# A change to a kernel

A Trainium2 kernel in Tile. Each change is traced through the code before it is run; then its result is given, and at the end why.

## The inputs

From the reference program:

~~~python
D_MODEL = 1024
BATCH = 1
SEQ = 512
DEPTH = 2
CTX_LEN = 256
GRID_W = 64
HEAD_DIM = 64
A_Q_HEADS = 6
A_KV_HEADS = 2
F_GROUPS = 4
F_GROUP_CH = 64
C_Q_HEADS = 6
C_KV_HEADS = 2
WINDOW = 128
Q_BLOCK = 128
ROPE_THETA = 10000.0
AXIS_ROT = HEAD_DIM // 2
D_FF = -(-8 * D_MODEL // (3 * 256)) * 256
NORM_EPS = 1e-6
NEG_INF = -1e30
Q_A_W = A_Q_HEADS * HEAD_DIM
KV_A_W = A_KV_HEADS * HEAD_DIM
F_W = F_GROUPS * F_GROUP_CH
Q_C_W = C_Q_HEADS * HEAD_DIM
KV_C_W = C_KV_HEADS * HEAD_DIM
IN_WIDTH = Q_A_W + 2 * KV_A_W + F_W + Q_C_W + 2 * KV_C_W
MIX_WIDTH = Q_A_W + F_W + Q_C_W
kernel_name = 'hybrid_dit_global_fourier_window_heads'
_drawn_inputs = setup_inputs
def setup_inputs(seed: int = 0) -> dict:
    key = jax.random.key(seed)
    ks = jax.random.split(key, 18)
    n = jax.random.normal
    f32 = jnp.float32
    return {
        'x': n(ks[0], (BATCH, SEQ, D_MODEL), f32),
        'c': n(ks[1], (BATCH, D_MODEL), f32),
        'ctx': n(ks[2], (BATCH, CTX_LEN, D_MODEL), f32),
        'c_ctx': n(ks[3], (D_MODEL,), f32),
        'w_ada': 0.02 * n(ks[4], (DEPTH, D_MODEL, 6 * D_MODEL), f32),
        'b_ada': 0.01 * n(ks[5], (DEPTH, 6 * D_MODEL), f32),
        'g_mix': 1.0 + 0.05 * n(ks[6], (DEPTH, D_MODEL), f32),
        'g_ffn': 1.0 + 0.05 * n(ks[7], (DEPTH, D_MODEL), f32),
        'w_in': n(ks[8], (DEPTH, D_MODEL, IN_WIDTH), f32) * D_MODEL ** -0.5,
        'q_norm': 1.0 + 0.05 * n(ks[9], (DEPTH, HEAD_DIM), f32),
        'k_norm': 1.0 + 0.05 * n(ks[10], (DEPTH, HEAD_DIM), f32),
        'sink': 0.5 * n(ks[11], (DEPTH, C_Q_HEADS), f32),
        'w_out': n(ks[12], (DEPTH, MIX_WIDTH, D_MODEL), f32) * MIX_WIDTH ** -0.5,
        'w_gate': n(ks[13], (DEPTH, D_MODEL, D_FF), f32) * D_MODEL ** -0.5,
        'w_up': n(ks[14], (DEPTH, D_MODEL, D_FF), f32) * D_MODEL ** -0.5,
        'w_down': n(ks[15], (DEPTH, D_FF, D_MODEL), f32) * D_FF ** -0.5,
        'g_final': 1.0 + 0.05 * n(ks[16], (D_MODEL,), f32),
    }
def setup_inputs(seed=0):
    import zlib
    import numpy as np
    out = dict(_drawn_inputs(seed))
    spreads = {}
    factors = {'b_ada': 3.653, 'g_mix': 4.863, 'q_norm': 8.0, 'k_norm': 8.0, 'sink': 8.0}
    for name, (base, spread) in spreads.items():
        noise = np.random.default_rng([zlib.crc32(name.encode()), seed]).standard_normal(out[name].shape)
        drawn = base * np.exp(spread * noise) if base else spread * noise
        out[name] = __import__('jax').numpy.asarray(drawn.astype(out[name].dtype))
    for name, factor in factors.items():
        out[name] = (out[name] * factor).astype(out[name].dtype)
    return out
~~~

## The kernel

This version passes the check below. Parts that the changes do not touch are left out, as marked.

~~~python
import math
from contextlib import ExitStack
import concourse.bass as bass
import concourse.tile as tile
from concourse import mybir
from concourse.masks import make_identity
from concourse._compat import with_exitstack
F32 = mybir.dt.float32
F32R = mybir.dt.float32r
BF16 = mybir.dt.bfloat16
AF = mybir.ActivationFunctionType
ALU = mybir.AluOpType
# ... lines 13 to 15 left out
P = 128
D = 1024
KB = D // P
SX = 512
SC = 256
T = SX + SC
TBX = SX // P
TBC = SC // P
TB = T // P
HD = 64
DFF = 2816
FB = DFF // P
DEPTH = 2
EPS = 1e-6
NEG = -1e30
XR = (0, SX)
CR = (SX, T)
C_COS, C_SIN, C_MLO, C_MHI, C_BDC, C_BDS = 0, 256, 512, 640, 768, 896
NCST = 1024
class Builder:
# ... lines 36 to 40 left out
        self.sm = pool(name="sm", bufs=4)
        self.wp = pool(name="wp", bufs=2)
# ... lines 43 to 46 left out
    def nm(self, s):
        self.n += 1
        return f"{s}_{self.n}"
    def const(self, shape, name, dt=F32):
        return self.cp.tile(shape, dt, name=name, tag=name)
    def lg(self):
        return self.lgp.tile([P, 2, 512], F32, name=self.nm("lg"), tag="lg")
    def mm(self):
        return self.mmp.tile([P, 512], F32, name=self.nm("mm"), tag="mm")
    def small(self, w, tag):
        return self.sm.tile([P, w], F32, name=self.nm(tag), tag=tag)
    def mm3(self, out, pairs):
        n = len(pairs)
        for i, (lh, ll, rh, rl) in enumerate(pairs):
            self.nc.tensor.matmul(out, lh, rh, start=(i == 0), stop=False)
            self.nc.tensor.matmul(out, lh, rl, start=False, stop=False)
            self.nc.tensor.matmul(out, ll, rh, start=False, stop=(i == n - 1))
    def split(self, hi, lo, src):
# ... lines 65 to 73 stand in the diff
        hs = []
        krow = src.rearrange("(k p) w -> p k w", p=P)
        step = min(nk, (2048 // w) // per * per)
        for k0 in range(0, nk, step):
            kn = min(step, nk - k0)
            r = self.raw()
            rv = r[:, 0 : kn * w].rearrange("p (k w) -> p k w", w=w)
            self.nc.sync.dma_start(rv, krow[:, k0 : k0 + kn, :])
            for s in range(0, kn, per):
                h, l = self.whl()
                n = min(per, kn - s)
                self.split(h[:, 0 : n * w], l[:, 0 : n * w], r[:, s * w : (s + n) * w])
                for j in range(n):
                    hs.append((h[:, j * w : (j + 1) * w], l[:, j * w : (j + 1) * w]))
        return hs
    def load_pair(self, src):
        r = self.raw()
        rv = r.rearrange("p (k w) -> p k w", w=256)
        self.nc.sync.dma_start(rv, src.rearrange("(k p) w -> p k w", p=P))
        return rv
    def pair_half(self, rv, j):
        h, l = self.whl()
        hv = h.rearrange("p (k w) -> p k w", w=P)
        lv = l.rearrange("p (k w) -> p k w", w=P)
        self.split(hv, lv, rv[:, :, j * P : (j + 1) * P])
        return hv, lv
    def setup(self):
        nc, a = self.nc, self.a
        self.ident = self.const([P, P], "ident")
        make_identity(nc, self.ident)
        self.identb = self.const([P, P], "identb", BF16)
# ... lines 105 to 113 left out
        self.mlo = self.const([P, P], "mlo", BF16)
        self.mhi = self.const([P, P], "mhi", BF16)
        self.bd = []
        with self.tc.tile_pool(name="su", bufs=1, reuse_waits="tile") as sp:
# ... lines 118 to 147 left out
        self.bada = [vt1[:, 48 * l : 48 * (l + 1)] for l in range(DEPTH)]
        self.gmix = [vt1[:, 96 + 8 * l : 104 + 8 * l] for l in range(DEPTH)]
        self.gffn = [vt1[:, 112 + 8 * l : 120 + 8 * l] for l in range(DEPTH)]
        self.ada = [self.const([P, 48, 2], f"ada{l}") for l in range(DEPTH)]
        self.smod = [[self.const([P, 8, 2], f"smod{l}{i}") for i in range(2)] for l in range(DEPTH)]
        self.xsc = self.dp.tile([P, KB, T], F32, name="xsc", tag="xsc")
    def layer_consts(self, l):
# ... lines 155 to 164 left out
        for i in range(2):
# ... lines 166 to 168 left out
            nc.gpsimd.tensor_tensor(c, self.cos, gb.to_broadcast([P, TBX, HD]), op=ALU.mult)
            nc.gpsimd.tensor_tensor(
                s[:, :, 0:32], self.sin[:, :, 0:32], gb[:, :, 32:64].to_broadcast([P, TBX, 32]), op=ALU.mult
            )
            nc.gpsimd.tensor_tensor(
                s[:, :, 32:64], self.sin[:, :, 32:64], gb[:, :, 0:32].to_broadcast([P, TBX, 32]), op=ALU.mult
# ... lines 175 to 209 stand in the diff
        self.nc.vector.scalar_tensor_tensor(
            self.smod[l][i], sc, 1.0, g.unsqueeze(2).to_broadcast([P, 8, 2]), op0=ALU.add, op1=ALU.mult
        )
    def sh(self, l, i, k, s):
        return self.ada[l][:, 24 * i + k, s : s + 1]
    def gt(self, l, i, k, s):
        return self.ada[l][:, 24 * i + 16 + k, s : s + 1]
    def sc(self, l, i, k, s):
        return self.smod[l][i][:, k, s : s + 1]
    def act(self):
        hi = [self.ap.tile([P, T], F32R, name=self.nm("ahi"), tag=f"ahi{k}") for k in range(KB)]
        lo = [self.ap.tile([P, T], F32R, name=self.nm("alo"), tag=f"alo{k}") for k in range(KB)]
        return hi, lo
    def rstd(self, ss, w, scale):
        ms = self.small(8, "ms")
        self.nc.vector.tensor_scalar(ms[:, 0:w], ss, scale, EPS, op0=ALU.mult, op1=ALU.add)
        r = self.small(8, "rs")
        self.nc.gpsimd.tensor_tensor(r[:, 0:w], ms[:, 0:w], self.mhalf[:, 0:w], op=ALU.pow)
# ... lines 228 to 270 stand in the diff
        if first:
            nc.scalar.square(acc[:, r0:r1], src[:, r0:r1])
            return
        sq = self.fp.tile([P, SX], F32, name=self.nm("sq"), tag="sq", bufs=2)
        nc.scalar.square(sq[:, 0 : r1 - r0], src[:, r0:r1])
        nc.vector.tensor_add(acc[:, r0:r1], acc[:, r0:r1], sq[:, 0 : r1 - r0])
    def stat_bc(self, acc, rng):
        nc = self.nc
        r0, r1 = rng
        n = (r1 - r0) // P
        ps = self.mm()
        for t in range(n):
# ... lines 283 to 289 stand in the diff
            self.ident.unsqueeze(1).to_broadcast([P, n, P]),
            r[:, 0:n].unsqueeze(2).to_broadcast([P, n, P]),
            op=ALU.mult,
        )
        bc = self.mm()
# ... lines 295 to 298 left out
    def norm_h(self, hi, lo, xt, bc, rng, l, i, s):
        nc = self.nc
        r0, r1 = rng
        w = r1 - r0
        for k in range(KB):
            shf = self.sh(l, i, k, s)
            hf = self.fp.tile([P, SX], F32, name=self.nm("hf"), tag="hf", bufs=2)
            nc.vector.scalar_tensor_tensor(
                hf[:, 0:w], xt[k][:, r0:r1], self.sc(l, i, k, s), bc, op0=ALU.mult, op1=ALU.mult
            )
            nc.scalar.activation(hi[k][:, r0:r1], hf[:, 0:w], AF.Identity, bias=shf)
# ... lines 310 to 319 stand in the diff
        for kd in "ac":
# ... lines 321 to 369 stand in the diff
        for kv in range(2):
            src = ps[64 * kv : 64 * kv + 64, 0:w]
            for half in range(2):
                nc.scalar.copy(K1[64 * half : 64 * half + 64, kv, r], src)
            nc.vector.tensor_sub(
                K2[64 * kv : 64 * kv + 64, r], src, K1[64 * kv : 64 * kv + 64, kv, r]
            )
# ... lines 377 to 390 stand in the diff
            ps.rearrange("p (h d) -> p h d", d=HD),
            r[:, 0:nh].unsqueeze(2).to_broadcast([P, nh, HD]),
            op=ALU.mult,
        )
# ... lines 395 to 416 stand in the diff
            else:
                nc.gpsimd.tensor_tensor(
                    out, y, self.g[:, i].unsqueeze(1).to_broadcast([P, nh, HD]), op=ALU.mult
# ... lines 420 to 426 stand in the diff
            else:
                nc.scalar.copy(out, src)
        if kind in ("ka", "kc"):
            V = self.V[kind[1]]
# ... lines 431 to 444 stand in the diff
        n = r1 - r0
# ... lines 446 to 470 stand in the diff
        n = (r1 - r0) // P
        t0 = r0 // P
        c0 = (0 if kd == "a" else 384) + pair * P
        ps = self.mm()
        for t in range(n):
            nc.tensor.transpose(ps[:, t * P : (t + 1) * P], self.Q[:, t0 + t, c0 : c0 + P], self.ident)
        out = []
        for j in range(2):
            h = 2 * pair + j
            kv = h // 3
# ... lines 481 to 595 stand in the diff
        full = l < DEPTH - 1
        w = self.a["w_out"][l]
        xt = [self.fp.tile([P, T], F32, name=self.nm("xt"), tag=f"x{k}", bufs=1) for k in range(KB)]
        e = T if full else SX
        for d in range(KB):
            nc.sync.dma_start(xt[d][:, 0:e], self.xsc[:, d, 0:e])
        acc = self.fp.tile([P, T], F32, name=self.nm("acc"), tag="acc", bufs=1)
        bcs = {}
        def one(d, wt, rng, s):
            r0, r1 = rng
            ps = self.mm()[:, 0 : r1 - r0]
            wh, wl = wt
# ... lines 608 to 613 left out
        for dp in range(KB // 2):
            rv = self.load_pair(w[:, dp * 256 : (dp + 1) * 256])
            for j in range(2):
# ... lines 617 to 619 left out
                if full:
                    if d < KB - 3:
                        one(d, wt, CR, 1)
                    else:
                        late.append((d, wt))
# ... lines 625 to 655 stand in the diff
                for k in range(KB):
                    for j in range(2):
                        for i in range(2):
                            o, (wh, wl) = lgs[j][:, i], ws[j][i]
# ... lines 660 to 683 stand in the diff
                    ps = self.mm()[:, 0 : r1 - r0]
                    ds = slice(d * P, (d + 1) * P)
                    self.mm3(
                        ps,
                        [
# ... lines 689 to 691 left out
                    )
                    nc.vector.scalar_tensor_tensor(
                        xt[d][:, r0:r1], ps, self.gt(l, 1, d, s), xt[d][:, r0:r1], op0=ALU.mult, op1=ALU.add
                    )
                    if p == npc - 1:
# ... lines 697 to 714 stand in the diff
                y = self.fp.tile([P, T], F32, name=self.nm("yf"), tag="u", bufs=8)
                nc.vector.scalar_tensor_tensor(
                    y[:, 0:SX], xt[d][:, 0:SX], self.gfin[:, d : d + 1], bc, op0=ALU.mult, op1=ALU.mult
                )
                ys.append(y)
            for tb in range(TBX):
                ps = self.mm()
                for j in range(4):
                    nc.tensor.transpose(ps[:, j * P : (j + 1) * P], ys[j][:, tb * P : (tb + 1) * P], self.ident)
# ... lines 724 to 755 stand in the diff
]
_OUTS = [((1, 512, 1024), "float32")]
_CONSTS = ["cst", "dcx", "dsx", "dcc", "dsc"]
@with_exitstack
def hybrid_dit_kernel(ctx: ExitStack, tc: tile.TileContext, *args):
    Builder(tc, ctx, dict(zip(_INS + _CONSTS + ["out"], args))).build()
def _constants():
# ... lines 763 to 765 left out
    rows = SX // 64
    row = np.repeat(np.arange(rows, dtype=f32), 64)
    col = np.tile(np.arange(64, dtype=f32), rows)
# ... lines 769 to 774 left out
    mlo = np.where(i[None, :] >= i[:, None], 0.0, NEG)
    mhi = np.where(i[None, :] <= i[:, None], 0.0, NEG)
    def dft(n):
# ... lines 778 to 788 left out
def kernel(**inputs):
# ... lines 790 to 797 left out
    for name, a in given.items():
        a = _np.ascontiguousarray(a)
        arrays[f"in_{name}_dram"] = a
        args.append(nc.dram_tensor(f"in_{name}_dram", a.shape, _mybir.dt.from_np(a.dtype), kind="ExternalInput").ap())
    for i, (shape, dtype) in enumerate(_OUTS):
        dt = _mybir.dt.from_np(_np.dtype(dtype))
        args.append(nc.dram_tensor(f"out_{i}_dram", shape, dt, kind="ExternalOutput").ap())
# ... lines 805 to 809 left out
~~~

## The check

Each version is built for the chip and then run in the instruction-level simulator with its race detector on. The run must end, and the outputs must be finite and agree with the reference within bounds. A version can fail by a data race, a semaphore race, a deadlock, NaN or inf, wrong values, a read of memory that it has not written, or a refusal by the build. The simulator fills memory that was never written with NaN and refuses most reads of bytes that still belong to an earlier tile. Tile gives a tile its slot at its first write; tiles of one tag take their slots in the order in which the code first writes them, while other ready work may be reordered; a deadlock over slots is found when the kernel is built. The race detector takes semaphore waits and drains, with what follows from them, as order. Queue order serves between TensorE's matmuls and transposes, except in the row-tile case below; on another engine it does not order a compute instruction's write after an earlier compute instruction's read, whatever the distance. It also counts as data races, when nothing orders them, two engines on one PSUM bank and 32-partition quadrant, reads included; two matmuls from different row tiles of one tiling mode into one bank and quadrant; and two Pool instructions in which different Q7 cores both read or both write the same 16 partitions, the cores being counted from each operand's start partition. A wait on an engine's compute instruction covers its earlier compute instructions. Most reads of SBUF or PSUM bytes last written under another tensor's name are refused, padding included.

## Change 1, to the kernel above

~~~diff
--- before.py
+++ after.py
@@ -65,9 +65,9 @@
         self.nc.scalar.copy(hi, src)
         self.nc.vector.tensor_sub(lo, src, hi)
     def whl(self, w=1024):
-        h = self.wp.tile([P, 1024], F32R, name=self.nm("wh"), tag="wh", bufs=6)
-        l = self.wp.tile([P, 1024], F32R, name=self.nm("wl"), tag="wl", bufs=6)
-        return h, l
+        return self.slot(F32R), self.slot(F32R)
+    def slot(self, dt):
+        return self.wp.tile([P, 1024], dt, name=self.nm("w"), tag="w", bufs=12)
     def raw(self):
         return self.wp.tile([P, 2048], F32, name=self.nm("raw"), tag="raw", bufs=2)
     def load_cols(self, src, nk, w, per):
@@ -175,35 +175,39 @@
             )
             self.gc.append(c)
             self.gs.append(s)
-    def adaln(self, l, g):
-        nc = self.nc
-        ps = self.mm()
+    def adaln(self, l, g, raw=None):
+        nc = self.nc
         w = self.a["w_ada"][l]
-        for k in range(KB):
-            r = self.raw()
+        st = {}
+        def step(k):
+            if k == 0:
+                st["ps"] = self.mm()
+            r = (raw or self.raw)()
             nc.sync.dma_start(r, w[k * P : (k + 1) * P, g * 2048 : (g + 1) * 2048])
             for j in range(4):
                 nc.tensor.matmul(
-                    ps[32 * j : 32 * j + 32, :],
+                    st["ps"][32 * j : 32 * j + 32, :],
                     self.ct[:, k, :],
                     r[:, j * 512 : (j + 1) * 512],
                     start=(k == 0),
                     stop=(k == KB - 1),
                     tile_position=(0, 32 * j),
                 )
-        sb = self.sm.tile([P, 512], F32, name=self.nm("asb"), tag="asb", bufs=1)
-        nc.scalar.copy(sb, ps)
-        pt = self.mm()
-        for cb in range(4):
-            nc.tensor.transpose(pt[:, cb * P : (cb + 1) * P], sb[:, cb * P : (cb + 1) * P], self.ident)
-        dst = self.ada[l][:, 16 * g : 16 * (g + 1), :].rearrange("p (j c) s -> p j c s", c=4)
-        src = pt.rearrange("p (c j s) -> p j c s", c=4, s=32)[:, :, :, 0:2]
-        b = self.bada[l][:, 16 * g : 16 * (g + 1)].rearrange("p (j c) -> p j c", c=4)
-        nc.vector.tensor_tensor(dst, src, b.unsqueeze(3).to_broadcast([P, 4, 4, 2]), op=ALU.add)
-        if g == 0:
-            self.mod(l, 0)
-        if g == 2:
-            self.mod(l, 1)
+        def last():
+            sb = self.sm.tile([P, 512], F32, name=self.nm("asb"), tag="asb", bufs=1)
+            nc.scalar.copy(sb, st["ps"])
+            pt = self.mm()
+            for cb in range(4):
+                nc.tensor.transpose(pt[:, cb * P : (cb + 1) * P], sb[:, cb * P : (cb + 1) * P], self.ident)
+            dst = self.ada[l][:, 16 * g : 16 * (g + 1), :].rearrange("p (j c) s -> p j c s", c=4)
+            src = pt.rearrange("p (c j s) -> p j c s", c=4, s=32)[:, :, :, 0:2]
+            b = self.bada[l][:, 16 * g : 16 * (g + 1)].rearrange("p (j c) -> p j c", c=4)
+            nc.vector.tensor_tensor(dst, src, b.unsqueeze(3).to_broadcast([P, 4, 4, 2]), op=ALU.add)
+            if g == 0:
+                self.mod(l, 0)
+            if g == 2:
+                self.mod(l, 1)
+        return [lambda k=k: step(k) for k in range(KB)] + [last]
     def mod(self, l, i):
         g = (self.gmix if i == 0 else self.gffn)[l]
         sc = self.ada[l][:, 24 * i + 8 : 24 * i + 16, :]
@@ -228,43 +232,45 @@
         return r
     def first_norm(self):
         nc, a = self.nc, self.a
-        xnt = [self.ip.tile([P, T], F32, name=self.nm("xnt"), tag=f"xnt{k}") for k in range(KB)]
+        ip = self.fp = self.ip
+        xt = [ip.tile([P, T], F32, name=self.nm("xt"), tag=f"xt{k}") for k in range(KB)]
         hi, lo = self.act()
-        for s, (src, (r0, r1), ntb) in enumerate(((a["x"][0], XR, TBX), (a["ctx"][0], CR, TBC))):
-            xs, xns = [], []
-            for tb in range(ntb):
-                xt = self.ip.tile([P, D], F32, name=self.nm("xin"), tag="xin", bufs=4)
-                nc.sync.dma_start(xt, src[tb * P : (tb + 1) * P, :])
-                sq = self.ip.tile([P, D], F32, name=self.nm("isq"), tag="isq", bufs=1)
-                ss = self.small(1, "iss")
-                nc.scalar.activation(sq, xt, AF.Square, accum_out=ss)
-                r = self.rstd(ss, 1, 1.0 / D)
-                xn = self.ip.tile([P, D], F32, name=self.nm("xn"), tag="xn", bufs=4)
-                nc.vector.tensor_scalar(xn, xt, r[:, 0:1], None, op0=ALU.mult)
-                xs.append(xt)
-                xns.append(xn)
-            w = r1 - r0
+        raw = lambda: ip.tile([P, 2048], F32, name=self.nm("ra"), tag="ra", bufs=3)
+        steps = self.adaln(0, 0, raw)
+        def load(src, rng, first):
+            r0, r1 = rng
+            n = (r1 - r0) // P
+            ms = self.small(8, "ims")
+            xs = []
+            for t in range(n):
+                xi = ip.tile([P, D], F32, name=self.nm("xin"), tag="xin", bufs=4)
+                nc.sync.dma_start(xi, src[t * P : (t + 1) * P, :])
+                sq = ip.tile([P, D], F32, name=self.nm("isq"), tag="isq", bufs=1)
+                nc.scalar.activation(sq, xi, AF.Square, accum_out=ms[:, t : t + 1])
+                xs.append(xi)
+            for f in first:
+                f()
             for k in range(KB):
                 ps = self.mm()
-                for tb in range(ntb):
-                    nc.tensor.transpose(ps[:, tb * P : (tb + 1) * P], xs[tb][:, k * P : (k + 1) * P], self.ident)
-                xe = self.ip.tile([P, SX], F32, name=self.nm("xe"), tag="xe", bufs=3)
-                nc.scalar.copy(xe[:, 0:w], ps[:, 0:w])
-                nc.scalar.dma_start(self.xsc[:, k, r0:r1], xe[:, 0:w])
-                ps = self.mm()
-                for tb in range(ntb):
-                    nc.tensor.transpose(ps[:, tb * P : (tb + 1) * P], xns[tb][:, k * P : (k + 1) * P], self.ident)
-                nc.vector.tensor_copy(xnt[k][:, r0:r1], ps[:, 0:w])
-        self.adaln(0, 0)
-        for s, (r0, r1) in enumerate((XR, CR)):
-            w = r1 - r0
-            for k in range(KB):
-                scl, shf = self.sc(0, 0, k, s), self.sh(0, 0, k, s)
-                nc.scalar.activation(hi[k][:, r0:r1], xnt[k][:, r0:r1], AF.Identity, bias=shf, scale=scl)
-                hf = self.ip.tile([P, SX], F32, name=self.nm("hf"), tag="hf", bufs=2)
-                nc.vector.tensor_scalar(hf[:, 0:w], xnt[k][:, r0:r1], scl, shf, op0=ALU.mult, op1=ALU.add)
-                nc.vector.tensor_sub(lo[k][:, r0:r1], hf[:, 0:w], hi[k][:, r0:r1])
-        return hi, lo
+                for t in range(n):
+                    nc.tensor.transpose(ps[:, t * P : (t + 1) * P], xs[t][:, k * P : (k + 1) * P], self.ident)
+                if k % 2:
+                    nc.scalar.copy(xt[k][:, r0:r1], ps[:, 0 : r1 - r0])
+                else:
+                    nc.vector.tensor_copy(xt[k][:, r0:r1], ps[:, 0 : r1 - r0])
+                nc.sync.dma_start(self.xsc[:, k, r0:r1], xt[k][:, r0:r1])
+            return self.bc(ms[:, 0:n], n)
+        bx = load(a["x"][0], XR, steps[0:3])
+        for f in steps[3:6]:
+            f()
+        ws = self.qkv_weights(0, 0)
+        for f in steps[6:]:
+            f()
+        self.norm_h(hi, lo, xt, bx, XR, 0, 0, 0)
+        outs = self.qkv_first(hi, lo, ws)
+        bc = load(a["ctx"][0], CR, ())
+        self.norm_h(hi, lo, xt, bc, CR, 0, 0, 1)
+        return hi, lo, ws, outs
     def stat_add(self, acc, src, rng, first):
         nc = self.nc
         r0, r1 = rng
@@ -283,7 +289,10 @@
             nc.tensor.matmul(
                 ps[:, t : t + 1], acc[:, r0 + t * P : r0 + (t + 1) * P], self.ones[:, 0:1], start=True, stop=True
             )
-        r = self.rstd(ps[:, 0:n], n, 1.0 / D)
+        return self.bc(ps[:, 0:n], n)
+    def bc(self, ss, n):
+        nc = self.nc
+        r = self.rstd(ss, n, 1.0 / D)
         dg = self.fp.tile([P, 4, P], F32, name=self.nm("dg"), tag="dg", bufs=1)
         nc.vector.tensor_tensor(
             dg[:, 0:n],
@@ -310,10 +319,32 @@
             nc.vector.scalar_tensor_tensor(
                 lo[k][:, r0:r1], hf[:, 0:w], shf, hi[k][:, r0:r1], op0=ALU.add, op1=ALU.subtract
             )
-    def qkv(self, l, hi, lo):
+    CHUNKS = (
+        ("qa", 0, 384, 2),
+        ("ka", 384, 256, 4),
+        ("kc", 1280, 256, 4),
+        ("qc", 896, 384, 2),
+        ("fb", 640, 256, 4),
+    )
+    def qkv_weights(self, l, ci):
+        kind, c0, w, per = self.CHUNKS[ci]
+        return self.load_cols(self.a["w_in"][l][:, c0 : c0 + w], KB, w, per)
+    def t2(self, shape, name, dt=F32):
+        return self.at.tile(shape, dt, name=self.nm(name), tag="s2", bufs=12)
+    def qkv_first(self, hi, lo, ws):
+        nc = self.nc
+        lgs = [self.lg(), self.lg()]
+        outs = [lgs[t // 2][:, t % 2, 0 : self.CHUNKS[0][2]] for t in range(TBX)]
+        for k in range(KB):
+            for t in range(TBX):
+                ts = slice(t * P, (t + 1) * P)
+                nc.tensor.matmul(outs[t], hi[k][:, ts], ws[k][0], start=(k == 0), stop=False)
+                nc.tensor.matmul(outs[t], hi[k][:, ts], ws[k][1], start=False, stop=False)
+                nc.tensor.matmul(outs[t], lo[k][:, ts], ws[k][0], start=False, stop=(k == KB - 1))
+        return outs
+    def qkv(self, l, hi, lo, ws, outs):
         nc = self.nc
         at = self.at
-        w_in = self.a["w_in"][l]
         full = l < DEPTH - 1
         self.Q = at.tile([P, TB, 768], F32, name=self.nm("Q"), tag="Q", bufs=1)
         self.K1, self.K2, self.V = {}, {}, {}
@@ -321,49 +352,36 @@
             self.K1[kd] = at.tile([P, 2, T], F32R, name=self.nm("K1"), tag="K1" + kd, bufs=1)
             self.K2[kd] = at.tile([P, T], F32R, name=self.nm("K2"), tag="K2" + kd, bufs=1)
             self.V[kd] = at.tile([P, TB, 2, P], F32R, name=self.nm("V"), tag="V" + kd, bufs=1)
-        self.fbt = {}
-        chunks = (
-            ("qa", 0, 384, 2, full),
-            ("ka", 384, 256, 4, True),
-            ("kc", 1280, 256, 4, True),
-            ("qc", 896, 384, 2, full),
-            ("fb", 640, 256, 4, full),
-        )
-        for ci, (kind, c0, w, per, with_ctx) in enumerate(chunks):
-            ws = self.load_cols(w_in[:, c0 : c0 + w], KB, w, per)
-            kr = None
+        self.fb = at.tile([P, TB, 256], F32, name=self.nm("fb"), tag="fb", bufs=1)
+        for ci, (kind, c0, w, per) in enumerate(self.CHUNKS):
+            with_ctx = full or kind in ("ka", "kc")
+            if ci > 0:
+                ws = self.qkv_weights(l, ci)
+            krs = None
             if kind in ("ka", "kc"):
-                kr = at.tile([P, TB, P], F32, name=self.nm("kr"), tag="t3", bufs=5)
+                kx, kc = self.t2([P, TBX, P], "kr"), self.t2([P, TBC, P], "kr")
+                krs = [kx[:, t] for t in range(TBX)] + [kc[:, t] for t in range(TBC)]
             def pairs(tb):
                 ts = slice(tb * P, (tb + 1) * P)
                 return [(hi[k][:, ts], lo[k][:, ts], ws[k][0], ws[k][1]) for k in range(KB)]
             tbs = list(range(TBX)) + (list(range(TBX, TB)) if with_ctx else [])
             if ci == 0:
-                lgs = [self.lg(), self.lg()]
-                outs = [lgs[t // 2][:, t % 2, 0:w] for t in range(TBX)]
-                prs = [pairs(t) for t in range(TBX)]
-                for k in range(KB):
-                    for t in range(TBX):
-                        lh, ll, rh, rl = prs[t][k]
-                        nc.tensor.matmul(outs[t], lh, rh, start=(k == 0), stop=False)
-                        nc.tensor.matmul(outs[t], lh, rl, start=False, stop=False)
-                        nc.tensor.matmul(outs[t], ll, rh, start=False, stop=(k == KB - 1))
                 for t in range(TBX):
-                    self.epilogue(kind, t, outs[t], kr)
+                    self.epilogue(kind, t, outs[t], krs)
                 tbs = tbs[TBX:]
             for tb in tbs:
                 ps = self.mm()[:, 0:w]
                 self.mm3(ps, pairs(tb))
-                self.epilogue(kind, tb, ps, kr)
-            if kr is not None:
+                self.epilogue(kind, tb, ps, krs)
+            if krs is not None:
                 kd = kind[1]
-                self.k_transpose(kd, kr, 0, TBX)
-                self.k_transpose(kd, kr, TBX, TBC)
-    def k_transpose(self, kd, kr, t0, n):
+                self.k_transpose(kd, krs, 0, TBX)
+                self.k_transpose(kd, krs, TBX, TBC)
+    def k_transpose(self, kd, krs, t0, n):
         nc = self.nc
         ps = self.mm()
         for t in range(n):
-            nc.tensor.transpose(ps[:, t * P : (t + 1) * P], kr[:, t0 + t, :], self.ident)
+            nc.tensor.transpose(ps[:, t * P : (t + 1) * P], krs[t0 + t], self.ident)
         r = slice(t0 * P, (t0 + n) * P)
         K1, K2 = self.K1[kd], self.K2[kd]
         w = n * P
@@ -377,14 +395,14 @@
     def head_norm(self, ps, nh):
         nc = self.nc
         w = nh * HD
-        sq = self.at.tile([P, T], F32, name=self.nm("hsq"), tag="t3", bufs=5)
+        sq = self.t2([P, 384], "hsq")
         nc.scalar.square(sq[:, 0:w], ps)
         ss = self.small(8, "hss")
         nc.vector.tensor_reduce(
             ss[:, 0:nh], sq[:, 0:w].rearrange("p (h d) -> p h d", d=HD), axis=AX.X, op=ALU.add
         )
         r = self.rstd(ss[:, 0:nh], nh, 1.0 / HD)
-        y = self.at.tile([P, T], F32, name=self.nm("y"), tag="t3", bufs=5)
+        y = self.t2([P, 384], "y")
         yv = y[:, 0:w].rearrange("p (h d) -> p h d", d=HD)
         nc.vector.tensor_tensor(
             yv,
@@ -395,22 +413,21 @@
         return yv
     def rope(self, out, y, nh, C, S, eng2, eng3):
         nc = self.nc
-        t = self.at.tile([P, T], F32, name=self.nm("rt"), tag="t3", bufs=5)
         w = nh * HD
-        t1 = t[:, 0:w].rearrange("p (h d) -> p h d", d=HD)
-        t2 = t[:, w : 2 * w].rearrange("p (h d) -> p h d", d=HD)
+        t1 = self.t2([P, 384], "t1")[:, 0:w].rearrange("p (h d) -> p h d", d=HD)
+        t2 = self.t2([P, 384], "t2")[:, 0:w].rearrange("p (h d) -> p h d", d=HD)
         bc = lambda v, n: v.unsqueeze(1).to_broadcast([P, nh, n])
         nc.vector.tensor_tensor(t1, y, bc(C, HD), op=ALU.mult)
         eng2.tensor_tensor(t2[:, :, 0:32], y[:, :, 32:64], bc(S[:, 0:32], 32), op=ALU.mult)
         eng2.tensor_tensor(t2[:, :, 32:64], y[:, :, 0:32], bc(S[:, 32:64], 32), op=ALU.mult)
         eng3.tensor_tensor(out, t1, t2, op=ALU.add)
-    def epilogue(self, kind, tb, ps, kr):
+    def epilogue(self, kind, tb, ps, krs):
         nc = self.nc
         isx = tb < TBX
         hv = lambda v: v.rearrange("p (h d) -> p h d", d=HD)
         if kind in ("qa", "ka"):
             i, nh = (0, 6) if kind == "qa" else (1, 2)
-            out = hv(self.Q[:, tb, 0:384] if kind == "qa" else kr[:, tb, :])
+            out = hv(self.Q[:, tb, 0:384] if kind == "qa" else krs[tb])
             y = self.head_norm(ps[:, 0 : nh * HD], nh)
             if isx:
                 self.rope(out, y, nh, self.gc[i][:, tb], self.gs[i][:, tb], nc.gpsimd, nc.vector)
@@ -420,7 +437,7 @@
                 )
         elif kind in ("qc", "kc"):
             nh = 6 if kind == "qc" else 2
-            out = hv(self.Q[:, tb, 384:768] if kind == "qc" else kr[:, tb, :])
+            out = hv(self.Q[:, tb, 384:768] if kind == "qc" else krs[tb])
             src = hv(ps[:, 0 : nh * HD])
             if isx:
                 self.rope(out, src, nh, self.cos[:, tb], self.sin[:, tb], nc.vector, nc.gpsimd)
@@ -431,14 +448,7 @@
             src = hv(ps[:, 128:256])
             self.split(V[:, tb, :, 0:HD], V[:, tb, :, HD:P], src)
         if kind == "fb":
-            h, l = self.fb_tile(tb)
-            self.split(h, l, ps)
-    def fb_tile(self, tb):
-        if tb // 2 not in self.fbt:
-            self.fbt[tb // 2] = tuple(
-                self.at.tile([P, 512], F32R, name=self.nm("fb"), tag="s2", bufs=7) for _ in range(2)
-            )
-        return tuple(t[:, (tb % 2) * 256 : (tb % 2) * 256 + 256] for t in self.fbt[tb // 2])
+            nc.scalar.copy(self.fb[:, tb, :], ps)
     def fourier(self, dft, rng, oh, ol):
         nc = self.nc
         r0, r1 = rng
@@ -446,25 +456,32 @@
         nb = n // P
         t0 = r0 // P
         ys = {}
-        for i in range(2):
-            ws = self.load_cols(dft[i], nb, n, 2)
-            for cb in range(2):
+        st = {}
+        def step(i, cb):
+            if not st:
+                st["h"], st["l"] = self.whl()
+                w = nb * 256
+                self.split(
+                    st["h"][:, 0:w], st["l"][:, 0:w], self.fb[:, t0 : t0 + nb, :].rearrange("p t c -> p (t c)")
+                )
+            if cb == 0:
+                st["w"] = self.load_cols(dft[i], nb, n, 2)
+            ws = st["w"]
+            ps = self.mm()[:, 0:n]
+            prs = []
+            for b in range(nb):
+                cs = slice(b * 256 + cb * P, b * 256 + (cb + 1) * P)
+                prs.append((st["h"][:, cs], st["l"][:, cs], ws[b][0], ws[b][1]))
+            self.mm3(ps, prs)
+            y = self.slot(F32R)
+            yh, yl = y[:, 0:n], y[:, n : 2 * n]
+            self.split(yh, yl, ps)
+            ys[i, cb] = (yh, yl)
+            if i == 1:
                 ps = self.mm()[:, 0:n]
-                prs = []
-                for b in range(nb):
-                    h, l = self.fb_tile(t0 + b)
-                    cs = slice(cb * P, (cb + 1) * P)
-                    prs.append((h[:, cs], l[:, cs], ws[b][0], ws[b][1]))
-                self.mm3(ps, prs)
-                yh = self.at.tile([P, T], F32R, name=self.nm("yh"), tag="t3", bufs=5)[:, 0:n]
-                yl = self.at.tile([P, T], F32R, name=self.nm("yl"), tag="t3", bufs=5)[:, 0:n]
-                self.split(yh, yl, ps)
-                ys[i, cb] = (yh, yl)
-            if i == 1:
-                for cb in range(2):
-                    ps = self.mm()[:, 0:n]
-                    self.mm3(ps, [(*self.bd[j], *ys[j, cb]) for j in range(2)])
-                    self.split(oh[3 + cb][:, r0:r1], ol[3 + cb][:, r0:r1], ps)
+                self.mm3(ps, [(*self.bd[j], *ys[j, cb]) for j in range(2)])
+                self.split(oh[3 + cb][:, r0:r1], ol[3 + cb][:, r0:r1], ps)
+        return [lambda i=i, cb=cb: step(i, cb) for i in range(2) for cb in range(2)]
     def q_pair(self, kd, pair, rng):
         nc = self.nc
         r0, r1 = rng
@@ -481,115 +498,136 @@
             hr = slice(64 * kv, 64 * kv + 64)
             lr = slice(64 - 64 * kv, 128 - 64 * kv)
             src = ps[64 * j : 64 * j + 64, 0 : n * P]
-            qt = self.at.tile([P, 512], F32R, name=self.nm("qt"), tag="s2", bufs=7)
+            qt = self.t2([P, 512], "qt", F32R)
             nc.scalar.activation(qt[hr, 0 : n * P], src, AF.Copy, scale=HD**-0.5)
             nc.vector.scalar_tensor_tensor(
                 qt[lr, 0 : n * P], src, HD**-0.5, qt[hr, 0 : n * P], op0=ALU.mult, op1=ALU.subtract
             )
             out.append(qt)
         return out
-    def head(self, kd, h, qt, rng, of):
-        nc = self.nc
-        isx = rng == XR
+    def soft(self, kd, h, qt, isx):
+        nc = self.nc
         nq = TBX if isx else TBC
         kv = h // 3
         hr = slice(64 * kv, 64 * kv + 64)
-        K1, K2, V = self.K1[kd], self.K2[kd], self.V[kd]
+        K1, K2 = self.K1[kd], self.K2[kd]
         sunk = kd == "c"
         neg = self.small(4, "neg")
         den = self.small(4, "den")
-        ptiles, col = [], []
-        for qb in range(nq):
-            if isx:
+        rows = []
+        if isx:
+            for qb in range(nq):
                 L = self.lg().rearrange("p a b -> p (a b)")
                 b0, b1 = (0, TBX - 1) if not sunk else (max(0, qb - 1), min(TBX - 1, qb + 1))
                 nl = b1 - b0 + 1
                 s0 = 512 - nl * P
-                segs = [(s0, b0 * P, nl * P), (512, SX, SC)]
-                cmap = {b: s0 + (b - b0) * P for b in range(b0, b1 + 1)}
-                cmap.update({TBX + j: 512 + j * P for j in range(TBC)})
-                e = 768
-            else:
-                L = self.mm()
-                s0, e = 0, SC
-                segs = [(0, SX, SC)]
-                cmap = {TBX + j: j * P for j in range(TBC)}
-            qs = slice(qb * P, (qb + 1) * P)
-            for c0, k0, w in segs:
-                nc.tensor.matmul(L[:, c0 : c0 + w], qt[:, qs], K1[:, kv, k0 : k0 + w], start=True, stop=False)
-                if sunk and isx and c0 < 512:
-                    for b, m in ((qb - 1, self.mlo), (qb + 1, self.mhi)):
-                        if b0 <= b <= b1:
-                            nc.tensor.matmul(
-                                L[:, cmap[b] : cmap[b] + P], self.identb, m, start=False, stop=False
-                            )
-                nc.tensor.matmul(L[:, c0 : c0 + w], qt[hr, qs], K2[hr, k0 : k0 + w], start=False, stop=True)
-            lv = L[:, s0:e]
+                cmap = {b: (b - b0) * P for b in range(b0, b1 + 1)}
+                cmap.update({TBX + j: (nl + j) * P for j in range(TBC)})
+                qs = slice(qb * P, (qb + 1) * P)
+                for c0, k0, w in ((s0, b0 * P, nl * P), (512, SX, SC)):
+                    o = L[:, c0 : c0 + w]
+                    nc.tensor.matmul(o, qt[:, qs], K1[:, kv, k0 : k0 + w], start=True, stop=False)
+                    if sunk and c0 < 512:
+                        for b, m in ((qb - 1, self.mlo), (qb + 1, self.mhi)):
+                            if b0 <= b <= b1:
+                                nc.tensor.matmul(
+                                    o[:, cmap[b] : cmap[b] + P], self.identb, m, start=False, stop=False
+                                )
+                    nc.tensor.matmul(o, qt[hr, qs], K2[hr, k0 : k0 + w], start=False, stop=True)
+                w = (nl + TBC) * P
+                pt = self.slot(F32)[:, 0:w]
+                rows.append((L[:, s0:768], pt, cmap))
+        else:
+            L = self.mm()
+            pt = self.slot(F32)
+            for qb in range(nq):
+                qs = slice(qb * P, (qb + 1) * P)
+                o = L[:, qb * SC : (qb + 1) * SC]
+                nc.tensor.matmul(o, qt[:, qs], K1[:, kv, SX:T], start=True, stop=False)
+                nc.tensor.matmul(o, qt[hr, qs], K2[hr, SX:T], start=False, stop=True)
+                rows.append((o, pt[:, qb * SC : (qb + 1) * SC], {TBX + j: j * P for j in range(TBC)}))
+        for qb, (lv, pt, cmap) in enumerate(rows):
             ng = neg[:, qb : qb + 1]
             nc.vector.tensor_reduce(ng, lv, axis=AX.X, op=ALU.max, negate=True)
             if sunk:
                 nc.vector.tensor_tensor(ng, ng, self.nsink[:, h : h + 1], op=ALU.min)
-            pt = self.wp.tile([P, 1024], F32, name=self.nm("p"), tag="wh", bufs=6)
-            nc.scalar.activation(pt[:, 0 : e - s0], lv, AF.Exp, bias=ng, accum_out=den[:, qb : qb + 1])
-            ptiles.append((pt, e - s0))
-            col.append({b: v - s0 for b, v in cmap.items()})
+            nc.scalar.activation(pt, lv, AF.Exp, bias=ng, accum_out=den[:, qb : qb + 1])
         if sunk:
             es = self.small(4, "es")
             nc.scalar.activation(es[:, 0:nq], neg[:, 0:nq], AF.Exp, bias=self.sink[:, h : h + 1])
             nc.vector.tensor_add(den[:, 0:nq], den[:, 0:nq], es[:, 0:nq])
         rc = self.small(4, "rc")
         nc.vector.reciprocal(rc[:, 0:nq], den[:, 0:nq])
-        for qb in range(nq):
-            pt, w = ptiles[qb]
-            nc.gpsimd.tensor_tensor(
-                pt[:, 0:w], pt[:, 0:w], rc[:, qb : qb + 1].to_broadcast([P, w]), op=ALU.mult
-            )
+        for qb, (lv, pt, cmap) in enumerate(rows):
+            nc.gpsimd.tensor_tensor(pt, pt, rc[:, qb : qb + 1].to_broadcast(list(pt.shape)), op=ALU.mult)
+        return [(pt, cmap) for _, pt, cmap in rows]
+    def combine(self, kd, h, isx, rows, of):
+        nc = self.nc
+        nq = len(rows)
+        kv = h // 3
+        V = self.V[kd]
         kbs = list(range(TBX, TB)) + (list(range(TBX)) if isx else [])
         po = self.mm()
         for i, kb in enumerate(kbs):
-            qbs = [q for q in range(nq) if kb in col[q]]
+            qbs = [q for q in range(nq) if kb in rows[q][1]]
             ps = self.mm()
             for q in qbs:
-                pt, c = ptiles[q][0], col[q][kb]
+                pt, c = rows[q][0], rows[q][1][kb]
                 nc.tensor.transpose(ps[:, q * P : (q + 1) * P], pt[:, c : c + P], self.ident)
             r = slice(qbs[0] * P, (qbs[-1] + 1) * P)
-            tt = self.wp.tile([P, 2, 512], F32R, name=self.nm("th"), tag="wl", bufs=6)
-            th, tl = tt[:, 0], tt[:, 1]
+            tt = self.slot(F32R)
+            th, tl = tt[:, 0:512], tt[:, 512:1024]
             self.split(th[:, r], tl[:, r], ps[:, r])
             nc.tensor.matmul(po[:, r], V[:, kb, kv, :], th[:, r], start=(i == 0), stop=False)
             nc.tensor.matmul(po[:, r], V[:, kb, kv, :], tl[:, r], start=False, stop=(i == len(kbs) - 1))
         w = nq * P
-        tmp = self.at.tile([64, 512], F32, name=self.nm("ot"), tag="s2", bufs=7)
+        tmp = self.t2([64, 512], "ot")
         nc.scalar.copy(tmp[:, 0:w], po[64:128, 0:w])
         ro = slice(64 * (h % 2), 64 * (h % 2) + 64)
         nc.vector.tensor_add(of[ro, 0:w], po[0:64, 0:w], tmp[:, 0:w])
-    def head_pair(self, kd, pair, rng, oh, ol):
-        qts = self.q_pair(kd, pair, rng)
-        of = self.at.tile([P, T], F32, name=self.nm("of"), tag="t3", bufs=5)
-        for j in range(2):
-            self.head(kd, 2 * pair + j, qts[j], rng, of)
-        kb = pair + (0 if kd == "a" else 5)
-        r0, r1 = rng
-        self.split(oh[kb][:, r0:r1], ol[kb][:, r0:r1], of[:, 0 : r1 - r0])
-    def attention(self, l):
+    def attention(self, l, fill):
         full = l < DEPTH - 1
         a = self.a
         oh, ol = self.act()
-        for pair in range(3):
-            self.head_pair("a", pair, XR, oh, ol)
-            if pair == 0:
-                if full:
-                    self.fourier((a["dcc"], a["dsc"]), CR, oh, ol)
-                self.fourier((a["dcx"], a["dsx"]), XR, oh, ol)
-            else:
-                if l == 0 or pair == 2:
-                    self.adaln(l, pair)
-        for pair in range(3):
-            self.head_pair("c", pair, XR, oh, ol)
+        for f in self.fourier((a["dcx"], a["dsx"]), XR, oh, ol):
+            f()
         if full:
-            for kd in "ac":
-                for pair in range(3):
-                    self.head_pair(kd, pair, CR, oh, ol)
+            for f in self.fourier((a["dcc"], a["dsc"]), CR, oh, ol):
+                f()
+        steps = [f for g in fill for f in g]
+        jobs = [("a", h, True) for h in range(6)] + [("c", h, True) for h in range(6)]
+        if full:
+            jobs = [(kd, h, False) for kd in "ac" for h in range(6)] + jobs
+        per = -(-len(steps) // (len(jobs) - 2))
+        queue, used = [], 0
+        qts = {}
+        ofs = {}
+        def finish():
+            kd, h, isx, rows, n = queue.pop(0)
+            key = (kd, h // 2, isx)
+            if h % 2 == 0:
+                ofs[key] = self.t2([P, 512], "of")
+            of = ofs[key]
+            self.combine(kd, h, isx, rows, of)
+            if h % 2 == 1:
+                kb = h // 2 + (0 if kd == "a" else 5)
+                r0, r1 = XR if isx else CR
+                self.split(oh[kb][:, r0:r1], ol[kb][:, r0:r1], of[:, 0 : r1 - r0])
+            for f in steps[0:per]:
+                f()
+            del steps[0:per]
+            return n
+        for kd, h, isx in jobs:
+            n = TBX if isx else 1
+            while queue and used + n > 8:
+                used -= finish()
+            if h % 2 == 0:
+                qts = dict(enumerate(self.q_pair(kd, h // 2, XR if isx else CR)))
+            queue.append((kd, h, isx, self.soft(kd, h, qts[h % 2], isx), n))
+            used += n
+        while queue:
+            finish()
+        assert not steps
         return oh, ol
     def w_out(self, l, oh, ol):
         nc = self.nc
@@ -625,31 +663,46 @@
         bx = self.stat_bc(acc, XR)
         for d, wt in late:
             one(d, wt, CR, 1)
+        ws = self.gate_up(l, 0)
         hi, lo = self.act()
         self.norm_h(hi, lo, xt, bx, XR, l, 1, 0)
-        if full:
-            bc = self.stat_bc(acc, CR)
-            self.norm_h(hi, lo, xt, bc, CR, l, 1, 1)
-        return xt, hi, lo
-    def ffn(self, l, xt, hi, lo, mid):
+        def ctx_part():
+            if full:
+                bc = self.stat_bc(acc, CR)
+                self.norm_h(hi, lo, xt, bc, CR, l, 1, 1)
+        return xt, hi, lo, ws, ctx_part
+    def gate_up(self, l, p):
+        cs = slice(p * 256, (p + 1) * 256)
+        rg = self.load_pair(self.a["w_gate"][l][:, cs])
+        ru = self.load_pair(self.a["w_up"][l][:, cs])
+        return [(self.pair_half(rg, j), self.pair_half(ru, j)) for j in range(2)]
+    def ffn(self, l, xt, hi, lo, ws, ctx_part, fill):
         nc = self.nc
         full = l < DEPTH - 1
-        wg, wu, wd = (self.a[n][l] for n in ("w_gate", "w_up", "w_down"))
+        wd = self.a["w_down"][l]
         rngs = [(XR, 0)] + ([(CR, 1)] if full else [])
         npc = FB // 2
         acc = self.fp.tile([P, T], F32, name=self.nm("acc"), tag="acc", bufs=1)
         for p in range(npc):
             cs = slice(p * 256, (p + 1) * 256)
-            rg = self.load_pair(wg[:, cs])
-            ru = self.load_pair(wu[:, cs])
-            ws = []
-            for j in range(2):
-                ws.append((self.pair_half(rg, j), self.pair_half(ru, j)))
+            if p > 0:
+                ws = self.gate_up(l, p)
             us = [
                 tuple(self.fp.tile([P, T], F32R, name=self.nm("u"), tag="u", bufs=8) for _ in range(2))
                 for _ in range(2)
             ]
-            lgs = []
+            def products(gu, j, r0, r1):
+                for i in range(2):
+                    wh, wl = ws[j][i]
+                    self.mm3(
+                        gu[:, i], [(wh[:, k], wl[:, k], hi[k][:, r0:r1], lo[k][:, r0:r1]) for k in range(KB)]
+                    )
+            def gated(gu, j, r0, r1):
+                sl = self.fp.tile([P, SX], F32, name=self.nm("sl"), tag="sl", bufs=2)[:, 0 : r1 - r0]
+                nc.scalar.activation(sl, gu[:, 0], AF.Silu)
+                nc.vector.tensor_tensor(sl, sl, gu[:, 1], op=ALU.mult)
+                uh, ul = us[j]
+                self.split(uh[:, r0:r1], ul[:, r0:r1], sl)
             if p == 0:
                 lgs = [self.lg(), self.lg()]
                 r0, r1 = XR
@@ -660,24 +713,16 @@
                             nc.tensor.matmul(o, wh[:, k], hi[k][:, r0:r1], start=(k == 0), stop=False)
                             nc.tensor.matmul(o, wh[:, k], lo[k][:, r0:r1], start=False, stop=False)
                             nc.tensor.matmul(o, wl[:, k], hi[k][:, r0:r1], start=False, stop=(k == KB - 1))
-            for (r0, r1), s in rngs:
-                n = r1 - r0
                 for j in range(2):
-                    if s == 0 and p == 0:
-                        gu = lgs[j]
-                    else:
-                        gu = self.lg() if s == 0 else self.mm().rearrange("p (a b) -> p a b", a=2)
-                        for i in range(2):
-                            wh, wl = ws[j][i]
-                            self.mm3(
-                                gu[:, i],
-                                [(wh[:, k], wl[:, k], hi[k][:, r0:r1], lo[k][:, r0:r1]) for k in range(KB)],
-                            )
-                    sl = self.fp.tile([P, SX], F32, name=self.nm("sl"), tag="sl", bufs=2)[:, 0:n]
-                    nc.scalar.activation(sl, gu[:, 0], AF.Silu)
-                    nc.vector.tensor_tensor(sl, sl, gu[:, 1], op=ALU.mult)
-                    uh, ul = us[j]
-                    self.split(uh[:, r0:r1], ul[:, r0:r1], sl)
+                    gated(lgs[j], j, r0, r1)
+                ctx_part()
+            for j in range(2):
+                for (r0, r1), s in rngs:
+                    if p == 0 and s == 0:
+                        continue
+                    gu = self.lg() if s == 0 else self.mm().rearrange("p (a b) -> p a b", a=2)
+                    products(gu, j, r0, r1)
+                    gated(gu, j, r0, r1)
             wd2 = self.load_cols(wd[cs, :], 2, D, 1)
             for (r0, r1), s in rngs:
                 for d in range(KB):
@@ -697,18 +742,21 @@
                         self.stat_add(acc, xt[d], (r0, r1), d == 0)
                         if full and s == 0:
                             nc.sync.dma_start(self.xsc[:, d, r0:r1], xt[d][:, r0:r1])
-            if p in mid:
-                mid[p]()
-        return acc
-    def next_norm(self, l, xt, acc):
+                if p == npc - 1 and s == 0:
+                    bx = self.stat_bc(acc, XR)
+            if p < npc - 1 and fill:
+                fill.pop(0)()
+        return acc, bx
+    def next_norm(self, l, xt, acc, bx):
+        ws = self.qkv_weights(l, 0)
         hi, lo = self.act()
-        for s, rng in enumerate((XR, CR)):
-            bc = self.stat_bc(acc, rng)
-            self.norm_h(hi, lo, xt, bc, rng, l, 0, s)
-        return hi, lo
-    def final(self, xt, acc):
-        nc = self.nc
-        bc = self.stat_bc(acc, XR)
+        self.norm_h(hi, lo, xt, bx, XR, l, 0, 0)
+        outs = self.qkv_first(hi, lo, ws)
+        bc = self.stat_bc(acc, CR)
+        self.norm_h(hi, lo, xt, bc, CR, l, 0, 1)
+        return hi, lo, ws, outs
+    def final(self, xt, bc):
+        nc = self.nc
         for g in range(2):
             ys = []
             for d in range(4 * g, 4 * g + 4):
@@ -724,32 +772,30 @@
                 o = self.fp.tile([P, 512], F32, name=self.nm("o"), tag="fo", bufs=4)
                 nc.scalar.copy(o, ps)
                 nc.sync.dma_start(self.a["out"][0, tb * P : (tb + 1) * P, g * 512 : (g + 1) * 512], o)
-    def attn_pool(self):
-        return self.tc.tile_pool(name="at", bufs=7, reuse_waits="tile")
     def build(self):
         tc = self.tc
+        pools = ExitStack()
+        def scope(name):
+            pools.close()
+            return pools.enter_context(tc.tile_pool(name=name, bufs=1, reuse_waits="tile"))
         self.setup()
         self.layer_consts(0)
-        with tc.tile_pool(name="ip", bufs=1, reuse_waits="tile") as ip:
-            self.ip = ip
-            hi, lo = self.first_norm()
+        self.ip = scope("ip")
+        state = self.first_norm()
         for l in range(DEPTH):
-            with tc.tile_pool(name="at", bufs=7, reuse_waits="tile") as at:
-                self.at = at
-                self.qkv(l, hi, lo)
-                oh, ol = self.attention(l)
-            with tc.tile_pool(name="fp", bufs=1, reuse_waits="tile") as fp:
-                self.fp = fp
-                xt, hi, lo = self.w_out(l, oh, ol)
-                mid = {}
-                if l + 1 < DEPTH:
-                    mid = {2: lambda: self.adaln(l + 1, 0), 5: lambda: self.adaln(l + 1, 1)}
-                    mid[7] = lambda: self.layer_consts(l + 1)
-                acc = self.ffn(l, xt, hi, lo, mid)
-                if l + 1 < DEPTH:
-                    hi, lo = self.next_norm(l + 1, xt, acc)
-                else:
-                    self.final(xt, acc)
+            self.at = scope("at")
+            self.qkv(l, *state)
+            more = l + 1 < DEPTH
+            oh, ol = self.attention(l, [self.adaln(l, g) for g in (1, 2)])
+            self.fp = scope("fp")
+            xt, *state = self.w_out(l, oh, ol)
+            acc, bx = self.ffn(l, xt, *state, self.adaln(l + 1, 0) if more else [])
+            if more:
+                self.layer_consts(l + 1)
+                state = self.next_norm(l + 1, xt, acc, bx)
+            else:
+                self.final(xt, bx)
+        pools.close()
 _INS = [
     "x", "c", "ctx", "c_ctx", "w_ada", "b_ada", "g_mix", "g_ffn", "w_in", "q_norm", "k_norm",
     "sink", "w_out", "w_gate", "w_up", "w_down", "g_final",
~~~

### Trace

Step 1, inventory in diff order.
- `whl`: tags "wh" and "wl" (6 each) become one tag "w" with 12 slots of 4096 bytes, handed out by `slot`.
- `adaln`: returns eight `step` closures and `last`; its PSUM tile is held in `st["ps"]`.
- `first_norm`: raw x is transposed into `xt`, normed by `norm_h`, and followed by `qkv_first`.
- `stat_bc`: its tail becomes `bc(ss, n)`.
- `qkv`: tag "t3" goes, "s2" has 12 slots; `kr` becomes `kx` and `kc`; `fb` is kept as F32.
- `fourier`: split at use, as steps; y takes one "w" slot.
- `head` becomes `soft` and `combine`, with a queue in `attention`.
- `w_out`/`ffn`: `gate_up` is early, `ctx_part` deferred, adaln steps filled in.
- `next_norm`, `final`, `build`: new state tuples and `scope`.

Step 2, is the number of "w" slots enough for weights? `qa` has w=384, per=2, step=min(8, 5//2*2)=4, so four `whl` calls, 8 slots. `ka` has per=4: two calls, 4 slots, 12 in all. `kc` then waits for `qa` slots, whose last reader is the `qa` ctx `mm3`, earlier in the code. In the FFN, `gate_up` makes four `pair_half` calls (8) and `wd2` two (4): 12. The three `late` pairs of `w_out` are read before `gate_up`. No later code is needed to free a slot.

Step 3, fourier over "w". XR: h, l (2), dft[0] (4), y00, y01 (2), dft[1] (4) make 12. y10 is the thirteenth. The dft[0] slots are last read in step (0,1), so four come free, and slots are taken from whatever is free, not by rotation. After that at most 2+2+4+2=10 are live. The indices: `w = nb*256` is 1024 for XR, 512 for CR; `b * 256 + cb * P` ends at 1024 for b=3, cb=1. y uses n:2n, at most 1024. `ys[0, cb]` exists before `step(1, cb)`. For layer 1, `fb` is written for tb 0 to 3 only, and CR fourier is skipped there by `if full`.

Step 4, the attention queue. An XR job holds four "w" slots, a CR job one, and `while queue and used + n > 8` keeps at most 8. Four remain for `tt` in `combine`, each freed by its two `po` matmuls. An XR job after eight CR jobs first finishes four, and their `pt` reads come first. Closed.

Step 5, can `soft` deadlock over "lg"? Four `lg` tiles are written before any reader appears in the code: the lg pool's depth is on a left-out line, and two is likely. The third tile's matmul would wait for the first tile's reduce and Exp. Those need qb 0's matmuls, a column each of `neg` and `den`, and one "w" slot; none needs PE work of qb 2. They run on VectorE and ScalarE, and ready work may pass a blocked first write. No cycle arises.

Step 6, columns in `soft`. For kd "c", qb=0: b0=0, b1=1, nl=2, s0=256; `o` = L[:,256:512], mask for b=1 at `o[:,128:256]`, ctx at pt columns 256 and 384; pt width 512. qb=2: b0=1, b1=3, s0=128, masks at 0 and 256, ctx from 384, width 640. For "a": width 768. `lv` is L[:, s0:768], equal in width. CR: both q blocks share a bank; the second `start=True` clears bits after the first group ended, data kept, as the Trainium skill's PSUM page states. Reads by VectorE and ScalarE in that bank are same-bank accesses that Tile orders.

Step 7, `combine`. i=0 is kb=4, present in every row, so `start` covers all columns; later subsets accumulate. `of` has rows 0:64 written by even h and 64:128 by odd h before `split`. `tmp` is read only on 64 partitions that it holds. GpSimd multiplies `pt` in SBUF, so it touches no PSUM.

Step 8, do the adaln steps finish in time? Layer 0: 24 jobs, per=ceil(18/22)=1, 24 finishes for 18 steps. Layer 1: 12 jobs, per=ceil(18/10)=2, 24 places. FFN: pops at p=0 to 8, nine steps done at p=8. `gt(l,0)` uses columns 16 to 23 (g=1), written before `w_out`; `mod(l,1)` needs 32 to 39 (g=2), also by then. Layer 1's `mod(1,0)` precedes `next_norm`. The held PSUM bank is its own tile, so other groups' starts do not clear it; its four matmuls are column tiles on row 0, in disjoint quadrants.

Step 9, "mm" pressure. Live together in attention: `st["ps"]`, `po`, and one or two `ps`. In the last FFN trip: `bx` beside down-projection tiles, adaln already over. The depth is unseen, but each waiter's release is earlier code, except where held tiles are two at most.

Step 10, `first_norm`. `ms` columns 0 to n-1 are written by `accum_out` before `rstd` reads `ms[:, 0:n]`. `self.fp = self.ip` precedes `dg` and `hf`. `steps[6:]` holds `last`, so ada and smod are written before `norm_h`. All `xt[k]` ranges are written before the DMA to `xsc`, which `w_out` reads later. `qkv_first` reads hi, lo only in XR; the CR columns come after. `bc` uses unseen lines 295 to 298; whether they name anything but n, r, dg is not shown.

Step 11, `ctx_part` reads the old `acc`, tag bufs=1. The new `acc` is first written at p=10, after `ctx_part` at p=0. CR `products` follow it. `ffn` argument order matches: hi, lo, ws, ctx_part, fill. `qkv(l, *state)` gets hi, lo, ws, outs. `outs` live in PSUM and ws in `wp`, so closing "ip" or "fp" does not free them.

Step 12, "s2": `kx`, `kc`, and four scratch tiles per epilogue; in attention two `qt`, one `of`, one `tmp`, plus overlap. Twelve is ample. K1 bytes and shapes are unchanged; `kx` is 2048 bytes, `y` 1536.

Step 13, space. "at" was 49152 + 7*2048 + 5*3072 = 78848; it is now 49152 + 6144 + 12*2048 = 79872, 1024 more. "w" is the same 49152. "ip" printed: 24576+16384+4096+24576+2048+4096 = 75776, below "at". The constants are partly unseen, so the total cannot be formed; growth is 1 KiB.

Step 14, forecast. No fault was met in the printed lines. The riskiest new access is the third `lg` write in `soft`, closed by the reduce and Exp of row 0, which need nothing that follows it. Remaining doubts are the 1 KiB of space and the unseen tail of `bc`. A pass is expected.

Verdict before the run: it passes the check (chance of passing: 80 in 100).

### Result

The version passed the check.

## Why change 1 passed

A near version deadlocked:

~~~text
DeadlockException: Deadlock detected!
Tile raw_416_2042 (needed by I-2043, InstDMACopy from kernel.py::81) is waiting for a slot of tag 'raw' of pool 'wp' (bufs=2); all of that tag's slots are held by raw_368_1858, raw_392_1948.
Tile w_364_1840 (needed by I-1841, InstTensorCopy from kernel.py::65) is waiting for a slot of tag 'w' of pool 'wp' (bufs=12); all of that tag's slots are held by w_294_1609, w_302_1634, w_307_1650, w_315_1675, w_320_1691, w_328_1716, w_334_1737, w_344_1776, w_345_1777, w_350_1793, w_352_1803, w_359_1818.
If the tiles on a line above must be live at the same time, raise bufs= for their tag or give some of them another tag.
[cut]
~~~

From that version to this one:

~~~diff
--- before.py
+++ after.py
@@ -590,10 +590,10 @@
         a = self.a
         oh, ol = self.act()
-        steps = []
+        for f in self.fourier((a["dcx"], a["dsx"]), XR, oh, ol):
+            f()
         if full:
-            steps += self.fourier((a["dcc"], a["dsc"]), CR, oh, ol)
-        steps += self.fourier((a["dcx"], a["dsx"]), XR, oh, ol)
-        for f in fill:
-            steps += f
+            for f in self.fourier((a["dcc"], a["dsc"]), CR, oh, ol):
+                f()
+        steps = [f for g in fill for f in g]
         jobs = [("a", h, True) for h in range(6)] + [("c", h, True) for h in range(6)]
         if full:
~~~

The easiest place to break was the shared tag "w" with `bufs=12` in `attention`. The queue rule `used + n > 8` lets waiting probability tiles hold 8 slots, and `combine` still needs a slot for `tt` before any `pt` is released.

In this version the fourier closures run in their own loops before the first job. Their `st["h"]`, `st["l"]`, weights and `ys` have their last readers in code before the first `soft`. At most 8 slots are then held by the queue, leaving 4 for `tt`.

The near version put the fourier closures into `steps`, run by `finish`: 4 + 4 + 18 = 26 steps, so `per` is ceil(26/22) = 2. After the first `finish`, `h`, `l` and the two `i=0` results stay live until later steps, and the next `soft` refills the queue to 8: 8 + 4 = 12.

The next `combine` asks for `tt`, w_364, whose write is the copy in `split`. The twelve listed holders fit by naming order (likely): seven tiles w_294 to w_334, then w_344, w_345, w_350, w_352 from fourier, then w_359. The queued tiles and the fourier tiles are released only by code after that `tt`. raw_416 waits behind it, in `load_cols`. The limiting rule, that a tag's live tiles cannot exceed its `bufs`, is in the message.

On a chip. No chip run of this version is shown, and a pass in the simulator leaves that open.

The trace in hindsight. The outcome was right, but steps 3 and 4 decided it only separately: step 3 counts fourier's "w" slots alone, step 4 the queue's alone. Neither says that the two never overlap because the fourier loops precede `jobs`, the real protection. Step 14 named the `lg` write as riskiest instead.

False: step 2, "whose last reader is the `qa` ctx `mm3`"; in layer 1 `with_ctx` is false for "qa" and the last reader is `qkv_first`. Step 12, "four scratch tiles per epilogue"; "qc" and "kc" take at most two, "fb" none.

Steps 5 and 9 rested on unseen pool depths, 10 and 13 on left-out lines. The pass settles these for the build and simulator: no slot deadlock, and the space fits.

To carry over. When work with slots live across closures is interleaved with a queue drawing on the same tag, add both sets of live slots and the slot the draining step needs, and compare the sum with `bufs`.
